# A change to a kernel

A Trainium2 kernel in Tile. Each change is traced through the code before it is run; then its result is given, and at the end why.

## The inputs

From the reference program:

~~~python
D_MODEL = 1024
BATCH = 1
SEQ = 512
DEPTH = 2
GRID_W = 64
CTX_LEN = 256
MIX_WIDTH = D_MODEL
RET_WIDTH = MIX_WIDTH // 2
POOL_WIDTH = MIX_WIDTH - RET_WIDTH
RET_HEADS = 4
RET_HEAD_DIM = RET_WIDTH // RET_HEADS
RET_CHUNK = 128
POOL_WINDOWS = (2, 4, 8, 16)
POOL_GROUPS = len(POOL_WINDOWS)
POOL_GROUP_DIM = POOL_WIDTH // POOL_GROUPS
IN_PROJ_WIDTH = 4 * RET_WIDTH + POOL_WIDTH
IN_PROJ_SPLITS = (RET_WIDTH, 2 * RET_WIDTH, 3 * RET_WIDTH, 4 * RET_WIDTH)
N_GROUPS = 4
EXPERTS_PER_GROUP = 8
N_EXPERTS = N_GROUPS * EXPERTS_PER_GROUP
TOP_K = 2
EXPERT_FF = D_MODEL // 2
MOE_BLOCK = 128
ROPE_BASE = 10000.0
NORM_EPS = 1e-6
kernel_name = "hybrid_retention_pool_hmoe_dit"
_drawn_inputs = setup_inputs
def setup_inputs(seed: int = 0) -> dict:
    key = jax.random.key(seed)
    ks = jax.random.split(key, 24)
    f32 = jnp.float32
    def nrm(k, shape, scale):
        return jax.random.normal(k, shape, f32) * scale
    gamma0 = 1.0 - 2.0 ** (-5.0 - np.arange(RET_HEADS, dtype=np.float32))
    logit0 = jnp.asarray(np.log(gamma0 / (1.0 - gamma0)), f32)
    return {
        "x": nrm(ks[0], (BATCH, SEQ, D_MODEL), 1.0),
        "c": nrm(ks[1], (BATCH, D_MODEL), 1.0),
        "ctx": nrm(ks[2], (BATCH, CTX_LEN, D_MODEL), 1.0),
        "c_ctx": nrm(ks[3], (D_MODEL,), 1.0),
        "ada_w": nrm(ks[4], (DEPTH, D_MODEL, 6 * D_MODEL), 0.5 * D_MODEL ** -0.5),
        "ada_b": nrm(ks[5], (DEPTH, 6 * D_MODEL), 0.02),
        "norm1_g": 1.0 + nrm(ks[6], (DEPTH, D_MODEL), 0.1),
        "w_in": nrm(ks[7], (DEPTH, D_MODEL, IN_PROJ_WIDTH), D_MODEL ** -0.5),
        "decay_fwd": logit0[None, :] + nrm(ks[8], (DEPTH, RET_HEADS), 0.05),
        "decay_bwd": logit0[None, :] + nrm(ks[9], (DEPTH, RET_HEADS), 0.05),
        "pool_w": nrm(ks[10], (DEPTH, POOL_GROUPS, POOL_GROUP_DIM, POOL_GROUP_DIM), POOL_GROUP_DIM ** -0.5),
        "pool_scale": 1.0 + nrm(ks[11], (DEPTH, POOL_WIDTH), 0.1),
        "w_out": nrm(ks[12], (DEPTH, MIX_WIDTH, D_MODEL), MIX_WIDTH ** -0.5),
        "norm2_g": 1.0 + nrm(ks[13], (DEPTH, D_MODEL), 0.1),
        "router_g_w": nrm(ks[14], (DEPTH, D_MODEL, N_GROUPS), D_MODEL ** -0.5),
        "router_g_b": nrm(ks[15], (DEPTH, N_GROUPS), 0.01),
        "router_e_w": nrm(ks[16], (DEPTH, D_MODEL, N_EXPERTS), D_MODEL ** -0.5),
        "router_e_b": nrm(ks[17], (DEPTH, N_EXPERTS), 0.01),
        "exp_w_gate": nrm(ks[18], (DEPTH, N_EXPERTS, D_MODEL, EXPERT_FF), D_MODEL ** -0.5),
        "exp_w_up": nrm(ks[19], (DEPTH, N_EXPERTS, D_MODEL, EXPERT_FF), D_MODEL ** -0.5),
        "exp_w_down": nrm(ks[20], (DEPTH, N_EXPERTS, EXPERT_FF, D_MODEL), EXPERT_FF ** -0.5),
        "final_norm_g": 1.0 + nrm(ks[21], (D_MODEL,), 0.1),
    }
def setup_inputs(seed=0):
    import zlib
    import numpy as np
    out = dict(_drawn_inputs(seed))
    spreads = {}
    factors = {'router_g_b': 32.017, 'router_e_b': 6.64}
    for name, (base, spread) in spreads.items():
        noise = np.random.default_rng([zlib.crc32(name.encode()), seed]).standard_normal(out[name].shape)
        drawn = base * np.exp(spread * noise) if base else spread * noise
        out[name] = __import__('jax').numpy.asarray(drawn.astype(out[name].dtype))
    for name, factor in factors.items():
        out[name] = (out[name] * factor).astype(out[name].dtype)
    return out
~~~

## The kernel

This version passes the check below. Parts that the changes do not touch are left out, as marked.

~~~python
import math
from contextlib import ExitStack
import concourse.bass as bass
import concourse.tile as tile
from concourse import mybir
from concourse._compat import with_exitstack
F32 = mybir.dt.float32
F16 = mybir.dt.float16
BF16 = mybir.dt.bfloat16
I32 = mybir.dt.int32
U32 = mybir.dt.uint32
AF = mybir.ActivationFunctionType
ALU = mybir.AluOpType
AX = mybir.AxisListType
ET = mybir.EngineType
D = 1024
NLAT = 512
NCTX = 256
DEPTH = 2
H = 4
KC = 8
NE = 32
FF = 512
CAP = 96
WS = 64.0
IWS = 1.0 / WS
VS = 1024.0
EPS = 1e-6
KSC = 128.0 ** -0.5
WINS = (2, 4, 8, 16)
# ... lines 31 to 36 stand in the diff
@with_exitstack
def kernel_body(ctx: ExitStack, tc: tile.TileContext, a: dict, out: bass.AP):
    nc = tc.nc
    pc = ctx.enter_context(tc.tile_pool(name="const", bufs=1))
    pg = ctx.enter_context(tc.tile_pool(name="g", bufs=NG))
    prw = ctx.enter_context(tc.tile_pool(name="r", bufs=NR))
    pw = ctx.enter_context(tc.tile_pool(name="w", bufs=10))
    ps_ = ctx.enter_context(tc.tile_pool(name="s", bufs=6))
    pp = ctx.enter_context(tc.tile_pool(name="p", bufs=8, space=bass.MemoryType.PSUM))
    pd = ctx.enter_context(tc.tile_pool(name="d", bufs=1, space=bass.MemoryType.DRAM))
    ctx.enter_context(tc.manual_schedule())
    def G(shape, dt, name):
        return pg.tile(shape, dt, name=name, tag="G")
    def R(shape, dt, name):
        return prw.tile(shape, dt, name=name, tag="R")
    def W(shape, dt, name="wt"):
        return pw.tile(shape, dt, name=name, tag="W")
    def S(shape, dt=F32, name="st"):
        return ps_.tile(shape, dt, name=name, tag="S")
    def P(shape, name="pt"):
        return pp.tile(shape, F32, name=name, tag="P")
    V, A, Q, T = nc.vector, nc.scalar, nc.gpsimd, nc.tensor
    modr = [pd.tile([4, 2, D], F32, name=f"modr{l}") for l in range(DEPTH)]
    xs = [pd.tile([6 * 128, D], F32, name=f"xs{l}") for l in range(DEPTH)]
    items = []
    def ada_item(l, s, c):
        if s == 0:
            return ("ada", l, s, c), a["ada0"][l, c], [128, 4, 512]
        return ("ada", l, s, c), a["ada_w"][l, :, 2048:4096].rearrange("(p c) f -> p c f", c=KC)[:, c, :], [128, 2048]
    def mod_item(l, sec, q):
        return ("mod", l, sec, q), a["ada_w"][l, :, sec * D:(sec + 1) * D].rearrange(
            "(p c) f -> p c f", c=KC)[:, 2 * q:2 * q + 2, :], [128, 2, D]
    def win_item(l, g, hf):
        return ("win", l, g, hf), a["w_in"][l, g, hf * 512:(hf + 1) * 512, :].rearrange(
            "(c p) f -> p c f", p=128), [128, 4, 512]
    def wout_item(l, n, hf):
        return ("wout", l, n, hf), a["w_out"][l, hf * 512:(hf + 1) * 512, n * 512:(n + 1) * 512].rearrange(
            "(c p) f -> p c f", p=128), [128, 4, 512]
    def exp_item(l, e, m, hf):
        if m < 2:
            src = a[("exp_w_gate", "exp_w_up")[m]][l, e, hf * 512:(hf + 1) * 512, :].rearrange(
                "(c p) f -> p c f", p=128)
            return ("exp", l, e, m, hf), src, [128, 4, 512]
        src = a["exp_w_down"][l, e, hf * 256:(hf + 1) * 256, :].rearrange("(c p) f -> p c f", p=128)
        return ("exp", l, e, m, hf), src, [128, 2, 1024]
    MATS = [4, 0, 1, 2, 3]
    pk = [ada_item(0, 1, c) for c in range(KC)] + [ada_item(1, 0, c) for c in range(KC)]
    mk = [mod_item(0, s, q) for s in (4, 5) for q in range(4)]
    ada_plan = [[[] for _ in range(20)]]
    for n in ADA_PE:
        ada_plan[0][n].append(pk.pop(0))
    for n in ADA_DVE:
        ada_plan[0][n].append(mk.pop(0))
    assert not pk and not mk
    mk = [(1, s, q) for s in range(2, 6) for q in range(4)]
    ada_plan.append([[mod_item(*mk[n - 4])] if n > 3 else [] for n in range(20)])
    for l in range(DEPTH):
        if l:
            items += [win_item(l, g, hf) for g in (4, 0) for hf in range(2)]
        else:
            for n in (0, 1, "w0", 2, 3, "w1", 4, 5, 6, 7):
                items.append(win_item(0, 4, int(n[1])) if isinstance(n, str) else ada_item(0, 0, n))
        for n in range(20):
            mi, sub = divmod(n, 4)
            if sub < 2 and l <= mi < 4:
                items.append(win_item(l, MATS[mi + 1], sub))
            if mi == 4 and sub >= 2:
                items.append(wout_item(l, 0, sub - 2))
            items += ada_plan[l][n]
        items += [wout_item(l, 1, 0), wout_item(l, 1, 1)]
        ex = [exp_item(l, e, m, hf) for e in range(NE) for m in range(3) for hf in range(2)]
        items += ex[:2]
        items += ex[2:]
    st = {"nl": 0, "ng": 0, "depth": 4}
    raws = {}
    def pump():
        while st["nl"] < len(items) and st["nl"] - st["ng"] < st["depth"]:
            key, src, shape = items[st["nl"]]
            t = R(shape, F32, "raw")
            nc.sync.dma_start(out=t, in_=src)
            raws[key] = t
            st["nl"] += 1
    def get(*key):
        assert items[st["ng"]][0] == key, (items[st["ng"]][0], key)
        if key not in raws:
            st["depth"] = max(st["depth"], 1)
            pump()
        t = raws.pop(key)
        st["ng"] += 1
        return t
    cf = pc.tile([128, a["cf"].shape[1]], F32, name="cf")
    cvt = pc.tile([128, 80], F32, name="cv")
# ... lines 129 to 131 left out
    sel = pc.tile([128, KC, 32], F32, name="sel")
# ... lines 133 to 138 left out
    for j in range(2):
        t = G([128, 2, D], F32, "x")
        nc.sync.dma_start(out=t, in_=x_src[j * 256:(j + 1) * 256, :].rearrange("(t p) d -> p t d", p=128))
        xt.append(t)
    nc.sync.dma_start(out=cf[:, 0:CF0], in_=a["cf"][:, 0:CF0])
    st["depth"] = 5
# ... lines 145 to 154 left out
    iot32 = cslice(32)
# ... lines 156 to 164 left out
    par = pc.tile([128, a["par"].shape[1]], F32, name="par")
# ... lines 166 to 170 left out
    ones_c = pc.tile([128, 1], F32, name="ones_c")
    V.memset(ones_c, 1.0 / 128.0)
    mhalf = pc.tile([128, 8], F32, name="mhalf")
    V.memset(mhalf, -0.5)
    ones32 = pc.tile([128, 32], F32, name="ones32")
    V.memset(ones32, 1.0)
    ones16 = pc.tile([128, 128], F16, name="ones16")
    V.memset(ones16, 1.0)
    tri16 = pc.tile([128, 128], F16, name="tri16")
    zero16 = pc.tile([1, 4 * CAP], F16, name="zero16")
    V.memset(zero16, 0.0)
    dpos = pc.tile([128, 128], F32, name="dpos")
    dneg = pc.tile([128, 128], F32, name="dneg")
    lg = pc.tile([128, 16], F32, name="lg")
    nlg = pc.tile([128, 16], F32, name="nlg")
    lg128 = pc.tile([128, 16], F32, name="lg128")
    cdec = pc.tile([128, 16], F32, name="cdec")
    kdec = pc.tile([128, 16], F32, name="kdec")
    def decay_tables():
        lgx = pc.tile([128, 4, 16], F32, name="lgx")
        u, z, z2, acc = (lgx[:, i, :] for i in range(4))
        V.tensor_scalar(u, dec, -1.0, None, op0=ALU.mult)
        V.tensor_tensor(u, u, dec, op=ALU.max)
        A.activation(u, u, AF.Exp, scale=-1.0)
        V.tensor_scalar(z, u, 2.0, None, op0=ALU.add)
        V.reciprocal(z, z)
        V.tensor_tensor(z, z, u, op=ALU.mult)
        V.tensor_tensor(z2, z, z, op=ALU.mult)
# ... lines 199 to 204 left out
        V.tensor_tensor(acc, acc, z, op=ALU.mult)
        V.tensor_scalar(lg, dec, 0.0, None, op0=ALU.min)
        V.scalar_tensor_tensor(lg, acc, -2.0, lg, op0=ALU.mult, op1=ALU.add)
        V.tensor_scalar(nlg, lg, -1.0, None, op0=ALU.mult)
        V.tensor_scalar(lg128, lg, 128.0, None, op0=ALU.mult)
# ... lines 210 to 213 left out
    abT = [pc.tile([128, 16, 2], F32, name=f"abT{l}") for l in range(DEPTH)]
    adaps = {}
    ada_late = []
    def ada_chunk(l, s, c):
        first, last = (c % 2 == 0, c % 2 == 1) if s == 0 else (c == 0, c == KC - 1)
        if first:
            adaps[l, s] = P([128, 512], "adap")
        pt = adaps[l, s]
        raw = get("ada", l, s, c)
        for j in range(4):
            if s == 0:
                lhs, rhs = sel[:, 4 * (c % 2) + j, :], raw[:, j, :]
            else:
                lhs, rhs = sel[:, c, :], raw[:, j * 512:(j + 1) * 512]
# ... lines 228 to 232 left out
        bt = W([128, 512], F32, "adab")
        if s == 0:
            V.tensor_copy(bt, pt)
            ada_late.append((l, c // 2, bt))
            return
        nc.sync.dma_start(out=bt, in_=a["adab1"])
        V.tensor_tensor(bt, pt, bt, op=ALU.add)
# ... lines 240 to 244 left out
    def mod_chunk(l, sec, q):
        nv = 2 if l == 0 or sec < 2 else 1
        raw = get("mod", l, sec, q)
        if q == 0:
            accs[l, sec] = R([128, nv, D], F32, "acc")
        if q == 2 and sec >= 2:
            bt = W([128, 512], F32, "adab")
            nc.sync.dma_start(out=bt[0:64 * nv], in_=a["adab"][l, sec - 2, 0:64 * nv])
            gt = None
            if sec == 4:
                gt = W([128, 512], F32, "adag")
                nc.sync.dma_start(out=gt[0:64 * nv], in_=a["gm"][l, 0:64 * nv])
            adabg[l, sec] = (bt, gt)
        acc = accs[l, sec]
        for i in range(2):
            for v in range(nv):
                w_ = sel[:, 2 * q + i, v:v + 1]
                if q == 0 and i == 0:
                    V.tensor_scalar(acc[:, v], raw[:, i], w_, None, op0=ALU.mult)
                else:
                    V.scalar_tensor_tensor(acc[:, v], raw[:, i], w_, acc[:, v], op0=ALU.mult, op1=ALU.add)
        pump()
        if q == 3:
            mod_done.append((l, sec, nv))
    mod_done = []
    def mod_sums(keep=0):
        while len(mod_done) > keep:
            l, sec, nv = mod_done.pop(0)
            acc = accs.pop((l, sec))
            if sec < 2:
                pt = P([128, KC, 2], "abp")
# ... lines 276 to 280 left out
                V.tensor_tensor(o, pt, adac[:, l, sec].unsqueeze(2).to_broadcast([128, KC, 2]), op=ALU.add)
                if sec:
                    V.scalar_tensor_tensor(o, o, 1.0, adac[:, l, 2].unsqueeze(2).to_broadcast([128, KC, 2]),
                                           op0=ALU.add, op1=ALU.mult)
                continue
            np_ = 64 * nv
            bt, gt = adabg.pop((l, sec))
            pt = P([128, 512], "adap")
            for j in range(2 * nv):
# ... lines 290 to 296 left out
            for j in range(2 * nv):
                nc.sync.dma_start(out=modr[l][sec - 2, j // 2, (j % 2) * 512:(j % 2 + 1) * 512].unsqueeze(0),
                                  in_=bt[32 * j:32 * j + 1, :])
    def ada_columns():
        while ada_late:
            l, q, bt = ada_late.pop(0)
            tp = P([128, 2, 2, 2], "abp")
# ... lines 304 to 307 left out
            for sec in range(2):
                V.tensor_tensor(o[:, sec], tp[:, sec], ad[:, sec, q].unsqueeze(2).to_broadcast([128, 2, 2]), op=ALU.add)
            V.scalar_tensor_tensor(o[:, 1], o[:, 1], 1.0, ad[:, 2, q].unsqueeze(2).to_broadcast([128, 2, 2]),
                                   op0=ALU.add, op1=ALU.mult)
    def mod_rows(l, sec, nv=2, tmp_=True):
        t = (R if tmp_ else G)([128, nv, D], F32, "modrow")
        nc.scalar.dma_start(out=t, in_=modr[l][sec, 0:nv].unsqueeze(0).to_broadcast([128, nv, D]))
        return t
    rwa = pc.tile([128, 2, KC, 36], F32, name="rwa")
    rba = pc.tile([128, 2, 36], F32, name="rba")
    def rms(xin, eng=None):
        sq = W([128, D], BF16, "sqj")
        ss = S([128, 1], F32, "ss")
        A.activation(sq, xin, AF.Square, accum_out=ss)
        (eng or V).tensor_scalar(ss, ss, 1.0 / D, EPS, op0=ALU.mult, op1=ALU.add)
        Q.tensor_tensor(ss, ss, mhalf[:, 0:1], op=ALU.pow)
        return ss
    def conv_half(t, hi, lo):
        A.activation(hi, t, AF.Copy, scale=WS)
        V.scalar_tensor_tensor(lo, t, WS, hi, op0=ALU.mult, op1=ALU.subtract)
    convs = {}
    def conv_w(kind, l, g, hf):
        if hf == 0:
            convs[kind, l, g] = (G([128, KC, 512], F16, "whi"), G([128, KC, 512], F16, "wlo"))
        hi, lo = convs[kind, l, g]
        t = get(kind, l, g, hf)
        conv_half(t, hi[:, 4 * hf:4 * hf + 4, :], lo[:, 4 * hf:4 * hf + 4, :])
# ... lines 335 to 339 left out
    def split(hi, lo, src, eng=None):
        A.activation(hi, src, AF.Copy)
        (eng or V).tensor_tensor(lo, src, hi, op=ALU.subtract)
    SEGS = ((0, 0, 4), (1, 4, 2))
    def x_transpose(xtiles, v, chunks, dst):
        nt = SEGS[v][2]
        pts = [P([128, 512], "xT") for _ in chunks]
# ... lines 347 to 352 left out
    def alloc_hT():
        return (G([128, KC, 512], F16, "hTh"), G([128, KC, 512], F16, "hTl"), G([128, 2, KC, 256], F16, "hTc"))
    mod_pend = []
    def mod_flush(keep=0):
        while len(mod_pend) > keep:
            lo, tmp, hi, eng = mod_pend.pop(0)
            eng.tensor_tensor(lo, tmp, hi, op=ALU.subtract)
    def modulate(l, hT, src, v, c, in_sbuf):
# ... lines 361 to 364 left out
        hi = hTh[:, c, :] if v == 0 else hTc[:, 0, c, :]
        lo = hTl[:, c, :] if v == 0 else hTc[:, 1, c, :]
# ... lines 367 to 370 left out
        else:
            tmp = W([128, 512], F32, "hmod")[:, :n]
            V.tensor_scalar(tmp, src, sc, sh, op0=ALU.mult, op1=ALU.add)
            A.activation(hi, src, AF.Identity, scale=sc, bias=sh)
        mod_pend.append((lo, tmp, hi, Q if c % 2 else V))
        mod_flush(2)
    def x_transpose_mod(l, xtiles, hT, v, chunks=range(KC)):
        nt = SEGS[v][2]
        gs_ = 4 if v == 0 else 2
        for c0 in chunks[::gs_]:
            pts = [P([128, 512], "xT") for _ in range(gs_)]
# ... lines 382 to 396 left out
        (eng or V).tensor_scalar(late[0], late[0], late[1], None, op0=ALU.mult)
    def proj_T(hT, wt, col, do_ctx=True, do_lat=True):
        hTh, hTl, hTc = hT
        hi, lo = wt
        sl = slice(col * 128, (col + 1) * 128)
        pl = pcx = None
        if do_lat:
            pl = P([128, 512], "pjl")
            for c in range(KC):
                mm3(pl, hi[:, c, sl], lo[:, c, sl], hTh[:, c, :], hTl[:, c, :], c == 0, c == KC - 1)
        if do_ctx:
            pcx = P([128, 512], "pjc")[:, 0:256]
            for c in range(KC):
                mm3(pcx, hi[:, c, sl], lo[:, c, sl], hTc[:, 0, c, :], hTc[:, 1, c, :], c == 0, c == KC - 1)
        return pl, pcx
    def pool_lat(hT, wt, pls, chunks, groups=range(4)):
        hi, lo = wt
        for c in chunks:
            for g in groups:
                sl = slice(g * 128, (g + 1) * 128)
                mm3(pls[g], hi[:, c, sl], lo[:, c, sl], hT[0][:, c, :], hT[1][:, c, :], c == 0, c == KC - 1)
    def proj_v(hT, wt, vt):
        hTh, hTl, hTc = hT
        hi, lo = wt
        sl = slice(256, 384)
        for t0, nt in ((0, 4), (4, 2)):
# ... lines 423 to 457 left out
        V.tensor_tensor(dm, dm, ident, op=ALU.add)
# ... lines 459 to 463 left out
        for t0, nt in ((0, 4), (4, 2)):
# ... lines 465 to 476 left out
        for dst, k_, t in ((pA[:, 0], f, 4), (pA[:, 1], b, 5), (pA[:, 2], f, 5), (pA[:, 3], b, 4),
                           (pB[:, 0], f, 0), (pC[:, 0], b, 3), (pB[:, 1], f, 1), (pC[:, 1], b, 2),
                           (pB[:, 2], f, 2), (pC[:, 2], b, 1)):
            T.matmul(dst, lhsT=k_[:, t, :], rhs=vt[:, t, :], start=True, stop=True)
        V.tensor_copy(sg_[:, 0:2], pA[:, 0:2])
        add = [(pA[:, 2], pA[:, 3])] + [(pB[:, i], pC[:, i]) for i in range(3)]
        for k_, (af, ab) in enumerate(add):
# ... lines 484 to 491 left out
        for t0, nt in job["segs"]:
# ... lines 493 to 499 left out
        for d, t0, nt in ((0, 0, 4), (1, 0, 4), (0, 5, 1), (1, 4, 1)):
# ... lines 501 to 508 left out
        for (t0, nt), sw in zip(job["segs"], job["sw"]):
# ... lines 510 to 528 left out
    def ret_mean(job):
        job["rs"] = []
        pm = P([128, 512], "pm")
        for (t0, nt), sq in zip(job["segs"], job["sq"]):
# ... lines 533 to 535 left out
        nt = sum(n for _, n in job["segs"])
# ... lines 537 to 540 left out
    def ret_out(job):
        rs = job["rs"]
        for (t0, nt), og in zip(job["segs"], job["og"]):
# ... lines 544 to 548 left out
            hi, lo = mix_dst(job["mix"], job["h"], t0 * 128, n)
            split(hi, lo, og[:, :n], Q)
    def pool_front(l, g, pl, pcx):
        w = WINS[g]
        nt = 808 if pcx is not None else 528
        pb = G([128, 2, 808], F32, "pb")
# ... lines 555 to 563 left out
        for o, n, src, _ in streams:
# ... lines 565 to 568 left out
        k_ = 2
# ... lines 570 to 575 left out
        for o, n, _, t0 in streams:
# ... lines 577 to 584 left out
    def pool_mm(pf, mix, pwt):
        l, g, cur, streams = pf
        for o, n, _, t0 in streams:
# ... lines 588 to 591 left out
            hi, lo = mix_dst(mix, 4 + g, t0, n)
# ... lines 593 to 669 left out
    def out_and_route(l, mix, job, nt):
        mh, ml, mc = mix
        nv = 2 if nt > 4 else 1
        wts = [convs.pop(("wout", l, 0))]
        rt = Route(l, nt)
        h2 = []
# ... lines 676 to 680 left out
        def y_mm(i, n, chunks, last):
            hi, lo = wts[n]
# ... lines 683 to 706 left out
        def norm2(i, last):
# ... lines 708 to 713 left out
            for n in range(2):
                sl = slice(n * 512, (n + 1) * 512)
                hf_ = W([128, 512], F32, "h2f")
                if last and n == 0:
                    A.activation(hf_, xx[:, sl], AF.Copy, scale=ss)
                    lows.append(conv_hi(l, 0, 2, 0))
# ... lines 720 to 724 left out
                hi, lo = ht[:, 0, i % 2, sl], ht[:, 1, i % 2, sl]
                A.activation(hi, hf_, AF.Copy)
                if last and n:
                    return lambda: V.tensor_tensor(lo, hf_, hi, op=ALU.subtract)
                Q.tensor_tensor(lo, hf_, hi, op=ALU.subtract)
# ... lines 730 to 733 left out
        def rt_tr(i, qs):
            for q in qs:
                pt = P([128, 4, 128], "h2p")
# ... lines 737 to 739 left out
                hb = W([128, 512], F32, "h2T")
                A.copy(hb, pt.rearrange("p m n -> p (m n)"))
                hb_t[i, q] = hb
        def rt_mm(i, wait=False):
            v = 0 if i < 4 else 1
            pr = P([128, 512], "prl")
# ... lines 746 to 752 left out
        def rt_logits(i):
            V.scalar_tensor_tensor(rt.L[:, i, 0:36], prs.pop(i)[:, 0:36], ssx[i], rba[:, 0 if i < 4 else 1, :],
# ... lines 755 to 757 left out
        def router_load():
            t = W([128, 128], F32, "rcol")
            for s_ in range(2):
                for v in range(nv):
                    o = (s_ * nv + v) * KC
                    nc.scalar.dma_start(out=t[o:o + KC, :], in_=modr[l][1 + s_, v].rearrange("(c p) -> c p", p=128))
            rcol.append(t)
        def router_cols():
            n = 2 * nv * KC
            pt = P([128, 512], "rcp")
            T.transpose(pt[:, 0:n], rcol[0][0:n, :], ident[0:n, 0:n])
            ab = W([128, 2, nv, KC], F32, "rab")
            V.tensor_copy(ab.rearrange("p s v c -> p (s v c)"), pt[:, 0:n])
            rcol[0] = ab
        def router_prep():
            ab = rcol[0]
            pb = P([128, 512], "rcb")
            for v in range(nv):
                V.tensor_tensor(rwa[:, v], rw[:, l], ab[:, 1, v].unsqueeze(2).to_broadcast([128, KC, 36]), op=ALU.mult)
                for c in range(KC):
                    T.matmul(pb[:, v * 36:(v + 1) * 36], lhsT=ab[:, 0, v, c:c + 1].to_broadcast([128, 128]),
                             rhs=rw[:, l, c, :], start=(c == 0), stop=(c == KC - 1))
                V.tensor_tensor(rba[:, v], pb[:, v * 36:(v + 1) * 36], rb[:, l, :], op=ALU.add)
        def load_rows(v):
            if v == 0:
                rows.append(R([128, nv, D], F32, "modrow"))
                nc.scalar.dma_start(out=rows[0], in_=modr[l][0, 0:nv].unsqueeze(0).to_broadcast([128, nv, D]))
            t = R([128, 2, D], F32, "modrow")
            (nc.sync if v else nc.scalar).dma_start(out=t, in_=modr[l][1:3, v].unsqueeze(0).to_broadcast([128, 2, D]))
            rows.append(t)
# ... lines 788 to 803 left out
        wts.append(convs.pop(("wout", l, 1)))
        ret_out(job)
        y_mm(0, 1, heads + pools, False)
        st["depth"] = NR - 2
        conv_e(l, 0, 0, 0)
        router_prep()
        for i in range(nt):
# ... lines 811 to 827 left out
            elif i:
                rt_mm(i - 1, lastt)
                if not lastt:
                    rt.choose(i - 1)
# ... lines 832 to 837 left out
            if i == 1:
                rt_mm(0)
                rt.choose(0)
            resid(i, 1, V)
            if lastt:
                rt_tr(i, (1,))
                rt_logits(i - 1)
                rt.choose(i - 1)
# ... lines 846 to 853 left out
        st["depth"] = NR
# ... lines 855 to 858 left out
        rt.positions(0, i)
        rt_logits(i)
        pe = W([128, nt, CAP], F16, "pe")
        rt.choose(i, [lambda j=j: make_sel(pe, rt.posm[:, :, 0:1], (j,), V) for j in range(i)])
        g0 = gather_first(h2, pe, nt, range(2))
        new_conv(l, 0, 2)
        low = norm2(i, True)
        rt.positions(i, nt)
        make_sel(pe, rt.posm[:, :, 0:1], (i,), V)
        low()
        g0 += gather_first(h2, pe, nt, range(2, 4))
        conv_lo(lows.pop())
        conv_lo(conv_hi(l, 0, 2, 1))
        return h2, rt, (pe, g0)
    class Route:
        def __init__(self, l, nt):
            self.nt = nt
            self.tmp = G([128, nt, 232], F32, "rtmp")
            self.L = self.tmp[:, :, 0:40]
            V.memset(self.L[:, :, 36:40], -1e30)
            self.ix = W([128, nt, 16], U32, "rix")
            self.oh = W([128, nt, 32], F16, "roh")
            self.v4 = pc.tile([128, nt, 32, 4], F16, name=f"rv{l}", tag="rv")
            self.posm = pc.tile([128, nt, 32], F32, name=f"rp{l}", tag="rp")
            self.ov = pc.tile([128, 6, 32], F32, name=f"ov{l}", tag="ov")
            self.novi = pc.tile([1, 1], I32, name=f"nov{l}")
        def choose(self, i, between=()):
# ... lines 886 to 906 left out
            V.tensor_scalar(o1, iot32, ef[:, 0:1], None, op0=ALU.is_equal)
            V.scalar_tensor_tensor(self.oh[:, i], iot32, ef[:, 1:2], o1, op0=ALU.is_equal, op1=ALU.add)
        def positions(self, i0, i1):
            nt, oh = i1 - i0, self.oh
            pos = P([128, 512], "pos")[:, 0:nt * 32].rearrange("p (t e) -> p t e", e=32)
# ... lines 912 to 915 left out
            V.scalar_tensor_tensor(self.posm[:, i0:i1], pos, 1.0, oh[:, i0:i1], op0=ALU.add, op1=ALU.mult)
        def values(self):
            nt, tmp, oh, v4 = self.nt, self.tmp, self.oh, self.v4
            g0, o1, o2, tv = tmp[:, :, 56:60], tmp[:, :, 120:152], tmp[:, :, 152:184], tmp[:, :, 184:216]
            gs, w1, w2, ex = (tmp[:, :, 220 + i] for i in range(4))
            def bc(x, n=32):
                return x.unsqueeze(2).to_broadcast([128, nt, n])
            V.tensor_tensor(g0, self.L[:, :, 32:36], bc(tmp[:, :, 40], 4), op=ALU.subtract)
            V.tensor_tensor(ex, tmp[:, :, 49], tmp[:, :, 48], op=ALU.subtract)
            A.activation(g0, g0, AF.Exp)
            A.activation(ex, ex, AF.Exp)
            V.tensor_tensor(o2, oh, o1, op=ALU.subtract)
            V.tensor_tensor(v4[:, :, :, 0], oh, bc(tokv[:, 0:nt]), op=ALU.mult)
            V.tensor_reduce(gs, g0, axis=AX.X, op=ALU.add)
            V.tensor_scalar(w1, ex, 1.0, None, op0=ALU.add)
            V.reciprocal(gs, gs)
            V.reciprocal(w1, w1)
            V.tensor_tensor(w1, w1, gs, op=ALU.mult)
            V.tensor_tensor(w2, w1, ex, op=ALU.mult)
            V.tensor_tensor(o1, o1, bc(w1), op=ALU.mult)
            V.tensor_tensor(o2, o2, bc(w2), op=ALU.mult)
            V.tensor_tensor(tv, o1, o2, op=ALU.add)
            V.tensor_scalar(tv, tv, VS, None, op0=ALU.mult)
            for q in range(1, 4):
                V.tensor_copy(v4[:, :, :, q], tv)
                if q < 3:
                    V.tensor_tensor(tv, tv, v4[:, :, :, q], op=ALU.subtract)
        def overflow(self):
            nt = self.nt
            cnt = P([128, 512], "cnt")[:, 0:32]
            for j in range(nt):
                T.matmul(cnt, lhsT=ones16, rhs=self.oh[:, j, :], start=(j == 0), stop=(j == nt - 1))
            ov = self.ov
            nb, cu, cv_ = ov[:, 0], ov[:, 1], ov[:, 2]
            V.tensor_copy(cv_, cnt)
            V.tensor_scalar(nb, cv_, float(CAP), None, op0=ALU.is_gt)
            m = 2
            while m * CAP < nt * 128:
                V.scalar_tensor_tensor(nb, cv_, float(m * CAP), nb, op0=ALU.is_gt, op1=ALU.add)
                m += 1
            src, dst = nb, cu
            for k_ in (1, 2, 4, 8, 16):
                V.tensor_copy(dst[:, 0:k_], src[:, 0:k_])
                V.tensor_tensor(dst[:, k_:], src[:, k_:], src[:, 0:32 - k_], op=ALU.add)
                src, dst = dst, (cv_ if dst is cu else cu)
            self.nb, self.cum = nb, src
            V.tensor_copy(self.novi, src[0:1, 31:32])
    def make_sel(dst, posb, tiles, eng=None):
        for i in tiles:
            (eng or Q).tensor_scalar(dst[:, i, :], iot1, posb[:, i, :], None, op0=ALU.is_equal)
    def gather_mm(h2, pe, nt, tiles, pts):
        for k, pt in pts:
            q, r = divmod(k, 2)
            for m in range(4):
                c = 4 * q + m
                for i in tiles:
                    T.matmul(pt[:, m, :], lhsT=h2[i // 2][:, r, i % 2, c * 128:(c + 1) * 128],
                             rhs=pe[:, i, :], start=False, stop=(i == nt - 1 and m == 3))
    def gather_first(h2, pe, nt, ks):
        pts = [(k, P([128, 4, CAP], "pgx")) for k in ks]
        for _, pt in pts:
            T.matmul(pt.rearrange("p m n -> p (m n)"), lhsT=zero16[0:1, 0:128], rhs=zero16[0:1, 0:4 * CAP],
                     start=True, stop=False)
        gather_mm(h2, pe, nt, range(nt - 1), pts)
        return pts
    def gather_last(h2, pe, nt, pts):
        gather_mm(h2, pe, nt, (nt - 1,), pts)
        xh = W([128, KC, CAP], F16, "xh")
        xl = W([128, KC, CAP], F16, "xl")
# ... lines 985 to 987 left out
    def gather(h2, pe, nt):
        xh = W([128, KC, CAP], F16, "xh")
        xl = W([128, KC, CAP], F16, "xl")
        for q in range(2):
            for r, dst in ((0, xh), (1, xl)):
                pt = P([128, 4, CAP], "pgx")
                for m in range(4):
                    c = 4 * q + m
                    for i in range(nt):
                        T.matmul(pt[:, m, :], lhsT=h2[i // 2][:, r, i % 2, c * 128:(c + 1) * 128],
                                 rhs=pe[:, i, :], start=(i == 0), stop=(i == nt - 1))
                if r == 0:
                    A.copy(dst[:, 4 * q:4 * q + 4, :], pt)
                else:
                    V.tensor_copy(dst[:, 4 * q:4 * q + 4, :], pt)
        return xh, xl
    def slot_vals(pe, v4e, nt):
        pv = P([128, 512], "psv")
        for i in range(nt):
            T.matmul(pv[0:CAP, 0:4], lhsT=pe[:, i, :], rhs=v4e(i), start=(i == 0), stop=(i == nt - 1))
        sv = S([128, 8], F32, "sv")
        si = S([128, 1], I32, "si")
        V.tensor_copy(sv[0:CAP, 0:1], pv[0:CAP, 0:1])
        V.tensor_reduce(sv[0:CAP, 1:2], pv[0:CAP, 1:4], axis=AX.X, op=ALU.add)
        V.tensor_scalar(sv[0:CAP, 1:2], sv[0:CAP, 1:2], IWS / VS, None, op0=ALU.mult)
        V.tensor_scalar(sv[0:CAP, 2:3], sv[0:CAP, 0:1], 0.5, 8192.0, op0=ALU.is_lt, op1=ALU.mult)
        V.scalar_tensor_tensor(si[0:CAP], sv[0:CAP, 0:1], -1.0, sv[0:CAP, 2:3], op0=ALU.add, op1=ALU.add)
        if nt > 4:
            V.tensor_scalar(sv[0:CAP, 4:5], sv[0:CAP, 0:1], NLAT + 0.5, None, op0=ALU.is_lt)
            V.tensor_scalar(sv[0:CAP, 5:6], sv[0:CAP, 0:1], NLAT + 0.5, None, op0=ALU.is_gt)
        return sv, si
    def gate_up(w, xe, out_ps):
        hi, lo = w
        xh, xl = xe
        for f in range(4):
            sl = slice(f * 128, (f + 1) * 128)
            for c in range(KC):
                mm3(out_ps[:, f, :], hi[:, c, sl], lo[:, c, sl], xh[:, c, :], xl[:, c, :], c == 0, c == KC - 1)
    def act_gate(pg_):
        sg = W([128, 4, CAP], F32, "sg")
        A.activation(sg, pg_, AF.Silu, scale=IWS)
        return sg
    def act_up(pu, sg):
        V.scalar_tensor_tensor(sg, pu, IWS, sg, op0=ALU.mult, op1=ALU.mult)
        at = W([128, 2, 4, CAP], F16, "at")
        A.copy(at[:, 0], sg)
        V.tensor_tensor(at[:, 1], sg, at[:, 0], op=ALU.subtract)
        return at
    def down(w, at, sv, yt):
        hi, lo = w
        for n in range(2):
            pt = P([128, 512], "pdn")
            for f in range(4):
                mm3(pt[0:CAP, :], at[:, 0, f, :], at[:, 1, f, :], hi[:, f, n * 512:(n + 1) * 512],
                    lo[:, f, n * 512:(n + 1) * 512], f == 0, f == 3)
            A.activation(yt[0:CAP, n * 512:(n + 1) * 512], pt[0:CAP, :], AF.Copy, scale=sv[0:CAP, 1:2])
    def gate_rows(yg, sv, g2r, nv):
        if nv == 1:
            return [g2r[0:CAP, 0, n * 512:(n + 1) * 512] for n in range(2)]
        gs = []
        for n in range(2):
            sl = slice(n * 512, (n + 1) * 512)
            gn = yg[0:CAP, 1, sl]
            gc = W([128, 512], F32, "gc")[0:CAP, :]
            Q.tensor_tensor(gn, g2r[0:CAP, 0, sl], sv[0:CAP, 4:5].to_broadcast([CAP, 512]), op=ALU.mult)
            Q.tensor_tensor(gc, g2r[0:CAP, 1, sl], sv[0:CAP, 5:6].to_broadcast([CAP, 512]), op=ALU.mult)
            Q.tensor_tensor(gn, gn, gc, op=ALU.add)
            gs.append(gn)
        return gs
    def scatter(l, yg, si, gs, eng):
        yt = yg[:, 0, :]
        for n in range(2):
            yn = yt[0:CAP, n * 512:(n + 1) * 512]
            eng.tensor_tensor(yn, yn, gs[n], op=ALU.mult)
        Q.indirect_dma_start(
            out=xs[l], out_offset=bass.IndirectOffsetOnAxis(ap=si[0:CAP, :1], axis=0),
            in_=yt[0:CAP, :], in_offset=None, bounds_check=6 * 128 - 1, oob_is_err=False,
            compute_op=ALU.add)
    def new_conv(l, e, m):
        shp = [128, KC, 512] if m < 2 else [128, 4, 1024]
        convs[l, e, m] = (G(shp, F16, "whi"), G(shp, F16, "wlo"))
    def conv_e(l, e, m, hf):
        if hf == 0:
            new_conv(l, e, m)
        hi, lo = convs[l, e, m]
        t = get("exp", l, e, m, hf)
        k_ = 4 if m < 2 else 2
        conv_half(t, hi[:, k_ * hf:k_ * hf + k_, :], lo[:, k_ * hf:k_ * hf + k_, :])
        pump()
    def conv_hi(l, e, m, hf):
        k_ = 4 if m < 2 else 2
        sl = slice(k_ * hf, k_ * hf + k_)
        hi, lo = convs[l, e, m]
        t = get("exp", l, e, m, hf)
        A.activation(hi[:, sl, :], t, AF.Copy, scale=WS)
        return lo[:, sl, :], t, hi[:, sl, :]
    def conv_lo(low):
        lo, t, hi = low
        V.scalar_tensor_tensor(lo, t, WS, hi, op0=ALU.mult, op1=ALU.subtract)
        pump()
    def moe(l, h2, rt, pe0, nt, post_load=None):
        nv = 2 if nt > 4 else 1
        posm, v4 = rt.posm, rt.v4
        pes = {}
        def prep(e):
            pe = W([128, nt, CAP], F16, "pe")
            make_sel(pe, posm[:, :, e:e + 1], range(nt))
            pes[e] = pe
        def front_x(e):
            return gather(h2, pes[e], nt)
# ... lines 1098 to 1103 stand in the diff
        rt.values()
        g2r = mod_rows(l, 3, nv, False)
        sv = None
# ... lines 1107 to 1115 stand in the diff
                gs = gate_rows(yg, sv, g2r, nv)
            pgt = P([128, 4, CAP], "pgate")
            gate_up(convs.pop((l, e, 0)), xe, pgt)
            sg = act_gate(pgt)
            if nx:
                conv_e(l, e + 1, 0, 0)
                if not early:
                    conv_e(l, e + 1, 0, 1)
            put = P([128, 4, CAP], "pup")
            gate_up(convs.pop((l, e, 1)), xe, put)
            at = act_up(put, sg)
            if sv is None:
                sv, si = front_v(e)
                rt.overflow()
# ... lines 1130 to 1136 stand in the diff
            elif l == 0:
                st["depth"] = 4
                conv_w("win", 1, 4, 0)
                conv_w("win", 1, 4, 1)
            else:
# ... lines 1142 to 1211 stand in the diff
    dtabs = decay_tables()
    next(dtabs)
    norm_in_place(xt)
    V.tensor_scalar(iot1, iot[:, 0:CAP], 1.0, None, op0=ALU.add)
    V.tensor_scalar(tri16, dtab, 0.0, None, op0=ALU.is_gt)
    V.tensor_scalar(dpos, dtab, 0.0, None, op0=ALU.max)
    V.tensor_scalar(dneg, dtab, -1.0, 0.0, op0=ALU.mult, op1=ALU.max)
    xT = [G([128, 4, 512], F32, "xTl") for _ in range(2)]
    x_transpose(xt, 0, range(4), xT)
    hT = alloc_hT()
    def quarter(q):
        for c in (2 * q, 2 * q + 1):
            ada_chunk(0, 0, c)
    def columns(q):
        ada_columns()
        for c in (2 * q, 2 * q + 1):
            modulate(0, hT, xT[c // 4][:, c % 4, :], 0, c, True)
    next(dtabs, None)
    quarter(0)
    wt = convs["win", 0, 4] = (G([128, KC, 512], F16, "whi"), G([128, KC, 512], F16, "wlo"))
    raw = get("win", 0, 4, 0)
    A.activation(wt[0][:, 0:2, :], raw[:, 0:2, :], AF.Copy, scale=WS)
    columns(0)
    V.scalar_tensor_tensor(wt[1][:, 0:2, :], raw[:, 0:2, :], WS, wt[0][:, 0:2, :], op0=ALU.mult, op1=ALU.subtract)
    mod_flush()
    conv_half(raw[:, 2:4, :], wt[0][:, 2:4, :], wt[1][:, 2:4, :])
    pump()
    pls = [P([128, 512], "pjl") for _ in range(4)]
    xc = G([128, 2, D], F32, "x")
    nc.sync.dma_start(out=xc, in_=c_src.rearrange("(t p) d -> p t d", p=128))
    xTc = G([128, KC, 256], F32, "xTc")
    for q in range(1, 4):
        pool_lat(hT, wt, pls, (2 * q - 2,))
        if q < 3:
            x_transpose(xt, 0, (2 * q + 2, 2 * q + 3), xT)
        else:
            x_transpose([xc], 1, range(2), [xTc])
            x_transpose([xc], 1, range(2, 4), [xTc])
        quarter(q)
        if q == 3:
            x_transpose([xc], 1, range(4, 6), [xTc])
        if q == 2:
            st["depth"] = 5
        pool_lat(hT, wt, pls, (2 * q - 1,), (0, 1))
        columns(q)
        mod_flush()
# ... lines 1258 to 1271 left out
    st["depth"] = 4
    mix, job = mixer(0, hT, True, pls)
    h2, rt, pe0 = out_and_route(0, mix, job, 6)
    moe(0, h2, rt, pe0, 6)
    xt = []
    for j in range(3):
        t = G([128, 2, D], F32, "x")
# ... lines 1279 to 1281 left out
        xt.append(t)
# ... lines 1283 to 1286 left out
    pls = [P([128, 512], "pjl") for _ in range(4)]
    for hf in range(2):
        conv_w("win", 1, 0, hf)
# ... lines 1290 to 1293 left out
    st["depth"] = 4
    mix, job = mixer(1, hT, False, pls)
    h2, rt, pe0 = out_and_route(1, mix, job, 4)
    fg = []
    def load_fg():
        fg.append(G([128, D], F32, "fg"))
        nc.scalar.dma_start(out=fg[0], in_=a["fng"].unsqueeze(0).to_broadcast([128, D]))
    moe(1, h2, rt, pe0, 4, load_fg)
    xf = []
    for i in range(4):
        xx = G([128, D], F32, "xf")
        (nc.scalar if i % 2 else nc.sync).dma_start(out=xx, in_=xs[1][i * 128:(i + 1) * 128, :])
        xf.append(xx)
    for i, xx in enumerate(xf):
        ss = rms(xx)
        V.scalar_tensor_tensor(xx, xx, ss, fg[0], op0=ALU.mult, op1=ALU.mult)
        nc.sync.dma_start(out=out[0, i * 128:(i + 1) * 128, :], in_=xx)
def _constants(np):
# ... lines 1312 to 1331 left out
    iot32 = np.broadcast_to(np.arange(32, dtype=f)[None], (128, 32))
    iotg = np.floor(iot32 / 8).astype(f)
# ... lines 1334 to 1338 left out
    pcol = np.stack([127 - p, p], axis=1).astype(f)
    dt = (np.arange(128)[None, :] - p[:, None]).astype(f)
    return np.concatenate([ident, edge, iot, iot32, iotg, tokv, colsel, pcol, dt, cos, sin], axis=1).astype(f)
def _arrays(inputs):
# ... lines 1343 to 1345 left out
    o = {n: g[n] for n in ("x", "ctx", "ada_w", "pool_w", "w_out", "exp_w_gate", "exp_w_up", "exp_w_down")}
# ... lines 1347 to 1349 left out
    adac = np.concatenate([b0, gn], axis=1).transpose(3, 0, 1, 2).reshape(128, 48)
    cs = np.stack([g["c"].reshape(128, KC), g["c_ctx"].reshape(128, KC)], axis=2).reshape(128, 16)
    dec = np.stack([g["decay_fwd"], g["decay_bwd"]], axis=1).reshape(1, 16)
    o["cvec"] = np.ascontiguousarray(np.concatenate([cs, adac, np.broadcast_to(dec, (128, 16))], axis=1))
    w = g["w_in"].reshape(DEPTH, D, 5, 4, 128)
    heads = w[:, :, 0:4].transpose(0, 3, 1, 2, 4).reshape(DEPTH, 4, D, 512)
    pool = w[:, :, 4].reshape(DEPTH, 1, D, 512)
    o["w_in"] = np.ascontiguousarray(np.concatenate([heads, pool], axis=1))
# ... lines 1358 to 1365 left out
    rw = np.concatenate([g["router_e_w"], g["router_g_w"]], axis=2)
    rw = rw.reshape(DEPTH, KC, 128, 36).transpose(2, 0, 1, 3).reshape(128, -1)
    rb = np.concatenate([g["router_e_b"], g["router_g_b"]], axis=1).reshape(1, 72)
    psc = g["pool_scale"].reshape(DEPTH, 4, 128).transpose(2, 0, 1).reshape(128, 8)
    o["par"] = np.ascontiguousarray(np.concatenate(
        [rw, np.broadcast_to(rb, (128, 72)), psc], axis=1))
    o["fng"] = g["final_norm_g"]
    return o
def kernel(**inputs):
# ... lines 1375 to 1382 left out
    o = nc.dram_tensor("out_0_dram", (1, NLAT, D), F32, kind="ExternalOutput").ap()
# ... lines 1384 to 1387 left out
~~~

## The check

Each version is built for the chip and then run in the instruction-level simulator with its race detector on. The run must end, and the outputs must be finite and agree with the reference within bounds. A version can fail by a data race, a semaphore race, a deadlock, NaN or inf, wrong values, a read of memory that it has not written, or a refusal by the build. The simulator fills memory that was never written with NaN and refuses most reads of bytes that still belong to an earlier tile. Tile gives a tile its slot at its first write; tiles of one tag take their slots in the order in which the code first writes them, while other ready work may be reordered; a deadlock over slots is found when the kernel is built.

## Change 1, to the kernel above

~~~diff
--- before.py
+++ after.py
@@ -31,6 +31,7 @@
 NG = 14
 NR = 7
 EARLY_UP = (28, 30)
+OVF = 8
 CF0 = 522
 ADA_PE = [0, 1, 2, 3, 4, 4, 6, 6, 8, 8, 10, 12, 12, 14, 16, 18]
 ADA_DVE = [5, 7, 9, 11, 13, 15, 17, 18]
@@ -1098,6 +1099,67 @@
         def front_v(e):
             pe = pes.pop(e)
             return slot_vals(pe, lambda i: v4[:, i, e, :], nt)
+        def overflow_blocks():
+            _, vals = nc.values_load_multi_w_load_instructions(
+                rt.novi[0:1, 0:1], engines=mybir.ALL_ENGINES, min_val=0, max_val=16)
+            nov = vals[0]
+            bc = pc.tile([128, 6], F32, name=f"bc{l}")
+            eix = pc.tile([1, 1], I32, name=f"eix{l}")
+            V.memset(bc[:, 0:1], -1.0)
+            with tc.If(nov > 0):
+                with tc.For_i(0, nov) as _i:
+                    V.tensor_scalar(bc[:, 0:1], bc[:, 0:1], 1.0, None, op0=ALU.add)
+                    cmp, eq = rt.ov[:, 3], rt.ov[:, 4]
+                    V.tensor_scalar(cmp, rt.cum, bc[:, 0:1], None, op0=ALU.is_le)
+                    V.tensor_reduce(bc[:, 1:2], cmp, axis=AX.X, op=ALU.add)
+                    V.tensor_tensor(cmp, cmp, rt.nb, op=ALU.mult)
+                    V.tensor_reduce(bc[:, 2:3], cmp, axis=AX.X, op=ALU.add)
+                    V.tensor_tensor(bc[:, 3:4], bc[:, 0:1], bc[:, 2:3], op=ALU.subtract)
+                    V.tensor_scalar(bc[:, 3:4], bc[:, 3:4], 1.0, float(CAP), op0=ALU.add, op1=ALU.mult)
+                    V.tensor_scalar(eq, iot32, bc[:, 1:2], None, op0=ALU.is_equal)
+                    V.tensor_copy(eix, bc[0:1, 1:2])
+                    _, ev = nc.values_load_multi_w_load_instructions(
+                        eix[0:1, 0:1], engines=[ET.SP], min_val=0, max_val=NE - 1)
+                    ev = ev[0]
+                    eqb = eq.unsqueeze(1).to_broadcast([128, nt, 32])
+                    pm = W([128, nt, 32], F32, "pm2")
+                    V.tensor_tensor(pm, posm, eqb, op=ALU.mult)
+                    pb = W([128, nt, 1], F32, "pb2")
+                    V.tensor_reduce(pb[:, :, 0], pm, axis=AX.X, op=ALU.add)
+                    V.tensor_scalar(pb[:, :, 0], pb[:, :, 0], bc[:, 3:4], None, op0=ALU.subtract)
+                    vb = W([128, nt, 4], F16, "vb2")
+                    for q in range(4):
+                        V.tensor_tensor(pm, v4[:, :, :, q], eqb, op=ALU.mult)
+                        vf = W([128, nt], F32, "vf2")
+                        V.tensor_reduce(vf, pm, axis=AX.X, op=ALU.add)
+                        V.tensor_copy(vb[:, :, q], vf)
+                    pe = W([128, nt, CAP], F16, "pe")
+                    make_sel(pe, pb, range(nt))
+                    xe = gather(h2, pe, nt)
+                    sv, si = slot_vals(pe, lambda i: vb[:, i, :], nt)
+                    rawb = R([128, 2048], F32, "raw")
+                    wb = [G([128, 4096], F16, n) for n in ("whi", "wlo")]
+                    def weights(m):
+                        hi, lo = (w.rearrange("p (c n) -> p c n", c=KC if m < 2 else 4) for w in wb)
+                        nm = ("exp_w_gate", "exp_w_up", "exp_w_down")[m]
+                        rr, k_ = (512, 4) if m < 2 else (256, 2)
+                        for hf in range(2):
+                            raw = rawb.rearrange("p (c n) -> p c n", c=k_)
+                            nc.sync.dma_start(out=raw, in_=a[nm][l, bass.ds(ev, 1), hf * rr:(hf + 1) * rr, :].rearrange(
+                                "a (c p) f -> p (a c) f", p=128))
+                            conv_half(raw, hi[:, k_ * hf:k_ * hf + k_, :], lo[:, k_ * hf:k_ * hf + k_, :])
+                        return hi, lo
+                    pgt = P([128, 4, CAP], "pgate")
+                    gate_up(weights(0), xe, pgt)
+                    sg = act_gate(pgt)
+                    put = P([128, 4, CAP], "pup")
+                    gate_up(weights(1), xe, put)
+                    at = act_up(put, sg)
+                    wd = weights(2)
+                    yg = G([128, 2, D], F32, "ye")
+                    gs = gate_rows(yg, sv, g2r, nv)
+                    down(wd, at, sv, yg[:, 0, :])
+                    scatter(l, yg, si, gs, V)
         st["depth"] = NR
         pes[0], g0 = pe0
         xe = gather_last(h2, pes[0], nt, g0)
@@ -1107,9 +1169,7 @@
         for e in range(NE):
             nx = e + 1 < NE
             early = e >= EARLY_UP[l]
-            if e == NE - 2:
-                st["depth"] = NR - 1
-            if nx:
+            if nx and e != OVF:
                 prep(e + 1)
             yg = G([128, 2, D], F32, "ye")
             if sv is not None:
@@ -1130,7 +1190,8 @@
                 gs = gate_rows(yg, sv, g2r, nv)
             if nx:
                 conv_e(l, e + 1, *((0, 1) if early else (1, 0)))
-                xe = front_x(e + 1)
+                if e != OVF:
+                    xe = front_x(e + 1)
                 if early:
                     conv_e(l, e + 1, 1, 0)
                 conv_e(l, e + 1, 1, 1)
@@ -1142,70 +1203,17 @@
                 post_load()
             down(convs.pop((l, e, 2)), at, sv, yg[:, 0, :])
             scatter(l, yg, si, gs, Q if nx else V)
+            if e == OVF - 2:
+                st["depth"] = NR - 1
+            if e == OVF:
+                overflow_blocks()
+                st["depth"] = NR
+                prep(e + 1)
+                xe = front_x(e + 1)
             if nx:
                 sv, si = front_v(e + 1)
                 conv_e(l, e + 1, 2, 0)
                 conv_e(l, e + 1, 2, 1)
-        _, vals = nc.values_load_multi_w_load_instructions(
-            rt.novi[0:1, 0:1], engines=mybir.ALL_ENGINES, min_val=0, max_val=16)
-        nov = vals[0]
-        bc = pc.tile([128, 6], F32, name=f"bc{l}")
-        eix = pc.tile([1, 1], I32, name=f"eix{l}")
-        V.memset(bc[:, 0:1], -1.0)
-        with tc.If(nov > 0):
-            with tc.For_i(0, nov) as _i:
-                V.tensor_scalar(bc[:, 0:1], bc[:, 0:1], 1.0, None, op0=ALU.add)
-                cmp, eq = rt.ov[:, 3], rt.ov[:, 4]
-                V.tensor_scalar(cmp, rt.cum, bc[:, 0:1], None, op0=ALU.is_le)
-                V.tensor_reduce(bc[:, 1:2], cmp, axis=AX.X, op=ALU.add)
-                V.tensor_tensor(cmp, cmp, rt.nb, op=ALU.mult)
-                V.tensor_reduce(bc[:, 2:3], cmp, axis=AX.X, op=ALU.add)
-                V.tensor_tensor(bc[:, 3:4], bc[:, 0:1], bc[:, 2:3], op=ALU.subtract)
-                V.tensor_scalar(bc[:, 3:4], bc[:, 3:4], 1.0, float(CAP), op0=ALU.add, op1=ALU.mult)
-                V.tensor_scalar(eq, iot32, bc[:, 1:2], None, op0=ALU.is_equal)
-                V.tensor_copy(eix, bc[0:1, 1:2])
-                _, ev = nc.values_load_multi_w_load_instructions(
-                    eix[0:1, 0:1], engines=[ET.SP], min_val=0, max_val=NE - 1)
-                ev = ev[0]
-                eqb = eq.unsqueeze(1).to_broadcast([128, nt, 32])
-                pm = W([128, nt, 32], F32, "pm2")
-                V.tensor_tensor(pm, posm, eqb, op=ALU.mult)
-                pb = W([128, nt, 1], F32, "pb2")
-                V.tensor_reduce(pb[:, :, 0], pm, axis=AX.X, op=ALU.add)
-                V.tensor_scalar(pb[:, :, 0], pb[:, :, 0], bc[:, 3:4], None, op0=ALU.subtract)
-                vb = W([128, nt, 4], F16, "vb2")
-                for q in range(4):
-                    V.tensor_tensor(pm, v4[:, :, :, q], eqb, op=ALU.mult)
-                    vf = W([128, nt], F32, "vf2")
-                    V.tensor_reduce(vf, pm, axis=AX.X, op=ALU.add)
-                    V.tensor_copy(vb[:, :, q], vf)
-                pe = W([128, nt, CAP], F16, "pe")
-                make_sel(pe, pb, range(nt))
-                xe = gather(h2, pe, nt)
-                sv, si = slot_vals(pe, lambda i: vb[:, i, :], nt)
-                ws = []
-                rawb = R([128, 2048], F32, "raw")
-                for m in range(3):
-                    shp = [128, KC, 512] if m < 2 else [128, 4, 1024]
-                    hi, lo = G(shp, F16, "whi"), G(shp, F16, "wlo")
-                    nm = ("exp_w_gate", "exp_w_up", "exp_w_down")[m]
-                    rr, k_ = (512, 4) if m < 2 else (256, 2)
-                    for hf in range(2):
-                        raw = rawb.rearrange("p (c n) -> p c n", c=k_)
-                        nc.sync.dma_start(out=raw, in_=a[nm][l, bass.ds(ev, 1), hf * rr:(hf + 1) * rr, :].rearrange(
-                            "a (c p) f -> p (a c) f", p=128))
-                        conv_half(raw, hi[:, k_ * hf:k_ * hf + k_, :], lo[:, k_ * hf:k_ * hf + k_, :])
-                    ws.append((hi, lo))
-                pgt = P([128, 4, CAP], "pgate")
-                gate_up(ws[0], xe, pgt)
-                sg = act_gate(pgt)
-                put = P([128, 4, CAP], "pup")
-                gate_up(ws[1], xe, put)
-                at = act_up(put, sg)
-                yg = G([128, 2, D], F32, "ye")
-                gs = gate_rows(yg, sv, g2r, nv)
-                down(ws[2], at, sv, yg[:, 0, :])
-                scatter(l, yg, si, gs, V)
     iot1 = pc.tile([128, CAP], F16, name="iot1")
     st["depth"] = NR
     pump()
~~~

### Trace

1. The diff, hunk by hunk.
- Hunk 1 adds `OVF = 8`.
- Hunk 2 defines `overflow_blocks()`: the old `If`/`For_i` block, with one pair `wb` (tag G, `[128, 4096]` F16) replacing three pairs. `weights(m)` is now called just before each use. Tags touched: W, S, P, R (`rawb`), G (`wb`, `yg`), and `xs[l]`.
- Hunk 3 drops the depth cut at `e == NE - 2` and skips `prep(9)` at the top of trip 8.
- Hunk 4 skips `front_x(9)` in the middle of trip 8.
- Hunk 5 sets depth 6 after `scatter` of trip 6. After `scatter` of trip 8 it calls the block, restores depth 7, and runs `prep(9)` and `front_x(9)`. It removes the old block after the loop.

2. Are the block's inputs written before it runs? `rt.novi`, `rt.cum` and `rt.nb` come from `rt.overflow()` under `if sv is None:`, which is trip 0. `v4` comes from `rt.values()` and `g2r` from `mod_rows`, both before the loop. `posm` comes from `positions` in `out_and_route`. `bc[:, 0:1]` is memset, and columns 1 to 3 are written before they are read. `g2r` is a closure variable bound before the call. Every input has an earlier writer.

3. Do the names leak? `sv`, `si`, `xe`, `pe`, `yg`, `gs`, `at` and `sg` are assigned inside the function, so they are its locals. After the call, `prep(9)` fills `pes[9]`, `xe = front_x(9)` reads it, and `front_v(9)` pops it. Trip 9 starts with `prep(10)`, and `xe`, `sv` and `si` all belong to expert 9. `early` is false at e = 8 (28 and 30), so trip 8 converts (9,0,0), (9,0,1), (9,1,0) and (9,1,1) before the block and (9,2,0), (9,2,1) after it. The order of `get` keys is unchanged, so the assert holds.

4. Is an R slot free for `rawb`? The block is scheduled as one unit. A prefetched raw tile whose reader stands after the block holds its slot across it. `pump` loads while `nl - ng < depth`. With depth 7, each `conv_e` does `get` (7 to 6 outstanding) and then `pump` (back to 7).
- End of trip 6: depth becomes 6. `conv_e(l,7,2,0)` gets one, leaving 6, and `6 < 6` is false, so nothing loads.
- `conv_e(l,7,2,1)`: 5, then pumped to 6.
- Trips 7 and 8: every conversion ends at 6.
- At the block: six raws are held, (9,2,0), (9,2,1), (10,0,0), (10,0,1), (10,1,0), (10,1,1).

`NR = 7` leaves one slot, freed once the raw of (9,1,1) is converted, which precedes the block. `g2r` is `mod_rows(l, 3, nv, False)`, tag G, so it takes no R slot. The `rows` tiles have their readers in `out_and_route`. The steady loop already runs 7 raws in 7 slots, and the printed `moe` loop allocates no other R tile. `rawb` gets the seventh slot.

5. After the block, depth is 7. `conv_e(l,9,2,0)` gets one (5) and pumps two (7). `rawb` has no reader left, so seven slots serve seven raws.

6. Does the removed cut at `e == NE - 2` leave the tail short? In layer 0 `items` continues into layer 1's weights, so depth 7 holds through trip 30. At trip 31 `st["depth"] = 4`, and `conv_w` consumes. No other R tile is allocated in the printed tail of `moe` now that `rawb` is gone from it. Each prefetched raw waits only for an earlier raw's conversion. Lines 1279 to 1293 are partly left out. The outstanding count at the end of `moe(0)` was 6 to 4 after two gets; it is now 7 to 5, out of 7 slots. In layer 1 `items` runs out and the depth does not matter.

7. G slots across the block, `NG = 14`, layer 0 (nt = 6).
- `h2`: indexed `h2[i // 2]`, three tiles; the allocation is left out, counted as G: 3.
- `g2r`: 1.
- `convs[l,9,0]` and `convs[l,9,1]`: 4.
- `rt.tmp`: last read in `values()`, free.
- Trip 8's `yg` and `convs[l,8,2]`: last read by `down` and `scatter`, before the block.
- Inside: `wb` 2 and `yg` 1.

The total is 11 of 14. For comparison, the steady loop at `down` holds 3 + 1 + `yg` + 2 + 4 = 11 and passes. Any long-lived G tile in left-out lines burdens both equally. In layer 1, `h2` is two tiles and `fg` is written only at trip 31, where the old block had to carry it. Each `wb` tile is 8192 bytes per partition, equal to `[128, KC, 512]` F16, so the tag size does not grow.

8. W, S and P across the block. With `prep(9)` and `front_x(9)` moved behind it, `pes[9]`, `xh` and `xl` are not live. `pes[8]` was popped at the end of trip 7, and `rt.oh` was last read in trip 0. Trip 8's `at`, `sv` and `si` end at `down` and `scatter`. No P tile stays open. Inside, the W, S and P allocations are those of the old block, with `yg` and `gc` still after `at`, so the pools start as empty as at the old position.

9. Is sharing `wb` safe? The views: for m < 2, c = 8 gives `[128, 8, 512]`; for m = 2, c = 4 gives `[128, 4, 1024]`. Both cover 4096 elements with dim 0 untouched. `raw` is `[128, 4, 512]` or `[128, 2, 1024]`, matching the slices `k_ * hf:k_ * hf + k_`.
- `weights(0)` writes both halves, and `gate_up` reads them into `pgt`.
- `weights(1)` overwrites them and is traced after those matmuls, so the tile's access history orders the write after the reads.
- `weights(2)` follows the second `gate_up`, and `down` reads `wd` after it.
- The next `For_i` trip begins behind the loop's back-edge barrier.

Each argument is evaluated before its `gate_up`, so every matmul sees the right matrix. `conv_half` keeps ScalarE and VectorE on SBUF operands with the dtypes as before.

10. Accumulating scatters into `xs[l]`. The Trainium skill, "DMA: Bandwidth & Descriptors", warns that an accumulating DMA beside another write of the same bytes loses data unless the earlier one's semaphore is awaited. `xs[l]` is a pool tile, `out=xs[l]` names all of it, and each scatter is a tracked write. The block's scatters fall between those of experts 8 and 9 in the same chain. Before the change they followed expert 31's in that chain. Only the order of fp32 additions into a row changes. Indices within one block are distinct tokens, and empty slots get 8191, beyond `bounds_check`.

11. Prefetch DMAs in flight at entry write six R slots that the block never touches. The weight DMAs inside use `nc.sync`, behind those six loads. Their slots were freed by conversions ahead of the block, so the queue drains. When `nov` is 0 the block is skipped and nothing after it reads its tiles.

12. Weighing. No step reached a failure. The closest margin is the R pool, exactly 6 + 1 = 7, secured by `if e == OVF - 2: st["depth"] = NR - 1`. The riskiest new access is `weights(1)` overwriting `wb`, closed by its place after `gate_up(weights(0), xe, pgt)` on tracked tiles. The residual risk is a slot deadlock from tiles allocated in left-out lines. The forecast is a pass.

Verdict before the run: it passes the check (chance of passing: 77 in 100).

### Result

The version passed the check.

## Why change 1 passed

A near version deadlocked:

~~~text
DeadlockException: Deadlock detected!
Tile whi_7362 (needed by I-7177, BassTileConditionalBlock from kernel.py::1109) is waiting for a slot of tag 'G' of pool 'g' (bufs=14); only 8 of that tag's slots are held (by h2_0_2934, h2_1_3136, h2_2_3346, modrow_3648, whi_7006, whi_7117, wlo_7007, wlo_7118), but this control-flow block can't start until as many are free as its body uses.
If the tiles on a line above must be live at the same time, raise bufs= for their tag or give some of them another tag.
  line 1392, in kernel: with tile.TileContext(nc) as tc:
~~~

From that version to this one:

~~~diff
--- before.py
+++ after.py
@@ -1139,7 +1139,7 @@
                     sv, si = slot_vals(pe, lambda i: vb[:, i, :], nt)
                     rawb = R([128, 2048], F32, "raw")
+                    wb = [G([128, 4096], F16, n) for n in ("whi", "wlo")]
                     def weights(m):
-                        shp = [128, KC, 512] if m < 2 else [128, 4, 1024]
-                        hi, lo = G(shp, F16, "whi"), G(shp, F16, "wlo")
+                        hi, lo = (w.rearrange("p (c n) -> p c n", c=KC if m < 2 else 4) for w in wb)
                         nm = ("exp_w_gate", "exp_w_up", "exp_w_down")[m]
                         rr, k_ = (512, 4) if m < 2 else (256, 2)
~~~

The tightest place tied to a run is tag G at the entry to `tc.If(nov > 0)`. The rule comes from the message: a control-flow block "can't start until as many are free as its body uses".

With the block moved behind trip 8, eight of the 14 G slots are held across it in layer 0. The message lists three `h2` tiles, `modrow_3648` (likely `g2r`) and two `whi`/`wlo` pairs (likely expert 9's gate and up weights, read only after the block). Six are free.

The near version ran `hi, lo = G(shp, F16, "whi"), G(shp, F16, "wlo")` in each of three `weights(m)` calls. With `yg` that is 7 tiles against 6 free slots, so `whi_7362` waited and the build deadlocked. Six free slots did not suffice, so all seven were counted, although code order never needs them together.

This version allocates `wb = [G([128, 4096], F16, n) for n in ("whi", "wlo")]` once: 8 + 2 + 1 = 11. Tile orders each rewrite of `wb` behind the preceding `gate_up` reads.

The original kernel also used 7 tiles, but after the loop, where the printed lines hold `h2`, `g2r` and one `win` pair: 6 + 7 = 13. Tag R fits exactly, 6 + 1 = 7, through `if e == OVF - 2: st["depth"] = NR - 1`. A chip run: not run.

The trace in hindsight. Step 7 decided it: its count of 3 + 1 + 4 held G tiles matches the eight in the near version's message, and 8 + 3 = 11 fits 14. It did not state that sharing `wb` is what makes the block fit; step 12 treated `wb` as an ordering risk. Step 7 guessed that `h2` is tag G, which the message confirms. Steps 4, 6 and 8 rested partly on left-out lines, and step 8 on likeness to the old block. The pass settles step 12's doubt about a slot deadlock from unseen tiles, and shows no race on `wb` or `xs[l]` on the paths that ran in the simulator.

To carry over. When a `tc.If` block moves into the middle of a prefetching loop, count for each tag the tiles held across its entry plus the tiles its body allocates, and compare the sum with `bufs`. A sum above `bufs` is not a deadlock by itself: in layer 0 this body allocates 14 W tiles against `bufs=10` and 9 P tiles against `bufs=8`, the printed lines hold none of those tags across the entry, and it built. Here three weight pairs allocated one after another did not fit, and one reused pair did.
